# Layer stack of mixers, FFN, mixture-of-experts, SSD with GLA, attention

A Trainium2 kernel in Tile, and a series of changes to it. Each change is traced through the code, then its result is given.

The residual stream `net.x` stays in SBUF as two row tiles of 128 tokens by 1024 channels while six stages update it. Weights arrive as 2048-column `raw` units and are split into high and low `Pair`s, and `mm3` makes each of their products from three TensorE matmuls into PSUM banks of tags "a" to "d", two slots each. Between stages a `Norm` object computes row sums of squares, scales the rows into `xr`, and transposes them into the channel-major `xT` pairs. `Norm2` fuses two consecutive norms: it keeps the gained rows in `x0` and writes the first norm's result back to `net.x` later, in `rest`. Data dependences, except those between two TensorE instructions, which get queue order only, and slot grants are ordered by the semaphores that the framework generates, and `issue_after` adds same-engine issue order.

## The inputs

The reference program's inputs, by name, type and shape:

~~~text
x: float32 [1, 256, 1024]
norm_mix: float32 [2, 1024]
norm_ffn: float32 [2, 1024]
norm_final: float32 [1024]
w_in: float32 [2, 1024, 2560]
conv_w: float32 [2, 3, 512]
lru_conv_w: float32 [2, 4, 512]
lru_conv_b: float32 [2, 512]
lru_wa: float32 [2, 8, 64, 64]
lru_ba: float32 [2, 512]
lru_wx: float32 [2, 8, 64, 64]
lru_bx: float32 [2, 512]
lru_lambda: float32 [2, 512]
w_out: float32 [2, 1024, 1024]
ffn_w_gate: float32 [1, 1024, 3584]
ffn_w_up: float32 [1, 1024, 3584]
ffn_w_down: float32 [1, 3584, 1024]
w_router: float32 [1, 1024, 8]
moe_w_gate: float32 [1, 8, 1024, 3584]
moe_w_up: float32 [1, 8, 1024, 3584]
moe_w_down: float32 [1, 8, 3584, 1024]
even_norm_2: float32 [1, 1024]
even_w_in_2: float32 [1, 1024, 5408]
even_conv_w_2: float32 [1, 4, 1280]
even_conv_b_2: float32 [1, 1280]
even_a_log_2: float32 [1, 16]
even_dt_bias_2: float32 [1, 16]
even_d_skip_2: float32 [1, 16]
even_ssd_norm_2: float32 [1, 1024]
even_gate_w2_2: float32 [1, 16, 512]
even_gate_b_2: float32 [1, 512]
even_gla_norm_2: float32 [1, 128]
even_w_out_2: float32 [1, 2048, 1024]
odd_norm_2: float32 [1, 1024]
odd_w_in_2: float32 [1, 1024, 4096]
odd_w_out_2: float32 [1, 1024, 1024]
final_norm_2: float32 [1024]
~~~

## The kernel

This version passes the check below. Parts that the changes do not touch are left out, as marked.

~~~python
from contextlib import ExitStack
import numpy as np
import concourse.bass as bass
import concourse.tile as tile
from concourse import mybir
from concourse.masks import make_identity
F32 = mybir.dt.float32
F32R = mybir.dt.float32r
BF16 = mybir.dt.bfloat16
I32 = mybir.dt.int32
AF = mybir.ActivationFunctionType
ALU = mybir.AluOpType
AX = mybir.AxisListType
PSUM = bass.MemoryType.PSUM
P = 128
S = 256
D = 1024
FF = 3584
NE = 8
CAP = 128
NJ = FF // 512
EPS = 1e-6
def _units():
    u = []
    def cols(name, key, lead, n0, halves=(0, 1)):
        for kh in halves:
            u.append(((*name, kh), key, lead, "cols", (kh, n0)))
    def rows(name, key, lead, r0):
        u.append((name, key, lead, "rows", r0))
    def mixer(l):
# ... lines 31 to 65 left out
UNITS = _units()
UNIT_AT = {u[0]: n for n, u in enumerate(UNITS)}
# ... lines 68 to 83 left out
_PV = {}
# ... lines 85 to 94 left out
NPV = _pv_layout()
# ... lines 96 to 99 left out
def _pack_small(i):
# ... lines 101 to 121 left out
    gains = np.concatenate(
        [
            i["norm_ffn"][1], i["norm_final"], i["final_norm_2"], np.tile(i["even_gla_norm_2"][0], 8),
# ... lines 125 to 136 left out
class Pair:
    def __init__(self, hi, lo):
        self.hi, self.lo = hi, lo
    def __getitem__(self, at):
        return Pair(self.hi[at], self.lo[at])
class Halves:
    def __init__(self, k, pairs):
        self.k = k // len(pairs)
        self.pairs = [
            Pair(*(t.rearrange("p (k n) -> p k n", k=self.k) for t in (pair.hi, pair.lo))) for pair in pairs
        ]
# ... lines 148 to 150 left out
class Net:
    def __init__(self, ctx, tc, a, out):
        self.tc, self.nc, self.a, self.out = tc, tc.nc, a, out
        nc = self.nc
        self.cp = ctx.enter_context(tc.tile_pool(name="cp", bufs=1))
        self.ps = ctx.enter_context(tc.tile_pool(name="ps", bufs=2, space=PSUM))
        self.n = 0
        self.since, self.behind, self.early = 4, [], []
        self.x = self.cp.tile([P, 2, D], F32, tag="x", name="x")
        self.ident = self.cp.tile([P, P], F32, tag="ident", name="ident")
        make_identity(nc, self.ident)
        self.ones = self.cp.tile([P, P], F32, tag="ones", name="ones")
        nc.gpsimd.memset(self.ones, 1.0)
        self.ones_b = self.cp.tile([P, P], BF16, tag="ones_b", name="ones_b")
        nc.gpsimd.memset(self.ones_b, 1.0)
        self.junk = self.cp.tile([P, 512], F32, tag="junk", name="junk")
        self.mhalf = self.cp.tile([P, 8], F32, tag="mhalf", name="mhalf")
        nc.gpsimd.memset(self.mhalf, -0.5)
    def load_x(self):
# ... lines 170 to 172 left out
        self.pvt = self.cp.tile([P, NPV], F32, tag="pv", name="pv")
        nc.scalar.dma_start(self.pvt, self.a["pv"])
        self.wr = self.cp.tile([P, 8, NE], F32, tag="wr", name="wr")
        nc.scalar.dma_start(self.wr, self.a["wr"])
    def name(self, base):
        self.n += 1
        return f"{base}_{self.n}"
# ... lines 180 to 183 left out
    def unit(self, *key, order=None):
        nc, wp = self.nc, self.wp
        raw = wp.tile([P, 2048], F32, tag="raw", bufs=self.wbufs[0], name=self.name("raw"))
# ... lines 187 to 190 left out
        return self.split(raw, 2048, parts if order else None)
    def after_norm(self, early=False):
        order = ExitStack()
        for ins in self.early if early else self.behind:
            order.enter_context(self.tc.issue_after(ins.ins))
        return order
    def split(self, raw, n, parts=None):
        nc, wp = self.nc, self.wp
        pairs = [
            Pair(*(
                wp.tile([P, D], F32R, tag=tag, bufs=self.wbufs[i], name=self.name(tag))
# ... lines 202 to 213 left out
        return pairs
    def cols(self, *key):
        return [self.unit_view(key + (kh,), 4) for kh in range(2)]
    def unit_view(self, key, k, order=None):
        return Halves(k, self.unit(*key, order=order))
    def w4(self, shape=(4, 256), dtype=F32, base="t"):
        n = int(np.prod(shape))
        t = self.wk.tile([P, n], dtype, tag="w4", bufs=self.w4_bufs, name=self.name(base))
        if len(shape) == 1:
            return t
        names = "abc"[: len(shape)]
        return t.rearrange(
            f"p ({' '.join(names)}) -> p {' '.join(names)}", **{c: s for c, s in zip(names, shape)}
        )
    def bank(self, tag, shape):
        n = int(np.prod(shape))
        t = self.ps.tile([P, n], F32, tag=tag, bufs=2, name=self.name("ps" + tag))
        if len(shape) == 1:
            return t
        names = "abc"[: len(shape)]
        return t.rearrange(
            f"p ({' '.join(names)}) -> p {' '.join(names)}", **{c: s for c, s in zip(names, shape)}
        )
    def to_pair(self, src, pair):
        nc = self.nc
        return [
# ... lines 240 to 242 left out
    def scratch(self, dp):
# ... lines 244 to 246 left out
        self.xd, self.yd = (dp.tile([S + P, D], F32, tag=n, name=n) for n in ("xd", "yd"))
        for d in (self.xd, self.yd):
            nc.gpsimd.dma_start(d[S:], none)
        self.ad = dp.tile([16, S], F32, tag="ad", name="ad")
    def gain(self, row):
        g = self.w4((D,), F32, "gain")
        self.nc.gpsimd.dma_start(g, self.a["gains"][row : row + 1, :].broadcast_to([P, D]))
        return g
    def squares(self, x, halves=(0, 1), s=None):
        if s is None:
            s = self.cp.tile([P, 2], F32, tag="squares", bufs=4, name=self.name("squares"))
        for h in halves:
            self.square = self.nc.scalar.activation(
                self.junk, x[:, 512 * h : 512 * h + 512], AF.Square, accum_out=s[:, h : h + 1]
            )
        return s
    def rstd(self, s):
        nc = self.nc
        r = self.cp.tile([P, 3], F32, tag="rstd", bufs=4, name=self.name("rstd"))
        nc.vector.tensor_scalar(r[:, 0:1], s[:, 0:1], 1.0 / D, EPS, op0=ALU.mult, op1=ALU.add)
        nc.vector.scalar_tensor_tensor(r[:, 1:2], s[:, 1:2], 1.0 / D, r[:, 0:1], op0=ALU.mult, op1=ALU.add)
        return r
    def scaled(self, r):
        self.pow = self.nc.gpsimd.tensor_tensor(out=r[:, 2:3], in0=r[:, 1:2], in1=self.mhalf[:, :1], op=ALU.pow)
        return r[:, 2:3]
    def transposed(self, t, src, out, halves=(0, 1), tags="ab"):
        nc = self.nc
        for kh in halves:
            b = self.bank(tags[kh], (4, P))
            for k in range(4):
                self.turned = nc.tensor.transpose(
                    b[:, k], src[:, (4 * kh + k) * P : (4 * kh + k + 1) * P], self.ident
                )
            last = out(kh, b)
        return last
    def warm(self, n):
        b = self.bank("a", (4, P))
        for _ in range(n):
            self.nc.tensor.matmul(
                b, self.ones_b, self.ones_b.unsqueeze(1).to_broadcast([P, 4, P]), start=True, stop=True
            )
    def into(self, t, xT):
        return lambda kh, b: self.to_pair(b, xT[kh][:, :, t * P : (t + 1) * P])
    def new_xT(self):
        return [Pair(self.w4((4, S), F32R, "xTh"), self.w4((4, S), F32R, "xTl")) for _ in range(2)]
    def mm3(self, out, stat, mov, first, last):
        nc = self.nc
        nc.tensor.matmul(out, stat.hi, mov.hi, start=first, stop=False)
        nc.tensor.matmul(out, stat.hi, mov.lo, start=False, stop=False)
        nc.tensor.matmul(out, stat.lo, mov.hi, start=False, stop=last)
    def proj_cm(self, w, xT, m, out):
        for kh in range(2):
            for k in range(4):
                self.mm3(
                    out, w[kh][:, k, m * P : (m + 1) * P], xT[kh][:, k], kh == 0 and k == 0, kh == 1 and k == 3
                )
    def block_cm(self, key, xT, tags="ab", first=False):
        w = self.cols(*key)
        if first:
            banks = [self.bank("cd"[m % 2], (S,)) for m in range(4)]
            for kh in range(2):
                for m in range(4):
                    for k in range(4):
                        self.mm3(
                            banks[m], w[kh][:, k, m * P : (m + 1) * P], xT[kh][:, k],
                            kh == 0 and k == 0, kh == 1 and k == 3,
                        )
            return banks
        banks = []
        for mp in range(2):
            b = self.bank(tags[mp], (2, S))
            for i in range(2):
                self.proj_cm(w, xT, 2 * mp + i, b[:, i])
            banks.append(b)
        return banks
    def out_proj(self, keys, lhs, scale=None, nxt=None):
        if nxt is not None:
            nxt.load()
# ... lines 325 to 343 left out
    def residual(self, t, banks, scale=None, nxt=None):
        nc = self.nc
        for h in range(2):
            xs = self.x[:, t, h * 512 : (h + 1) * 512]
            if scale is None:
                nc.vector.tensor_tensor(out=xs, in0=banks[h], in1=xs, op=ALU.add)
            else:
                nc.vector.scalar_tensor_tensor(xs, banks[h], scale(t), xs, op0=ALU.mult, op1=ALU.add)
        if nxt is not None:
            nxt.tile(t)
    def softplus(self, v, out, pool):
        nc = self.nc
        p, n = v.shape
        def tmp():
            return pool.tile([P, n], F32, tag=f"sp{n}", bufs=5, name=self.name("sp"))[:p]
# ... lines 359 to 392 left out
    def mixer_params(self):
        nc = self.nc
        lam = self.pvt[:, _PV["lam"][0] : _PV["lam"][0] + 8]
        self.sp2 = self.cp.tile([P, 8], F32, tag="sp2", name="sp2")
        neg = self.cp.tile([P, 8], F32, tag="neglam", name="neglam")
# ... lines 398 to 400 left out
        self.an = self.cp.tile([P, 1], F32, tag="an", name="an")
        nc.scalar.activation(self.an[:16], self.pv("alog")[:16], AF.Exp)
        self.sm4 = self.cp.tile([P, 8], F32, tag="sm4", name="sm4")
        nc.vector.tensor_scalar_mul(self.sm4, self.sp2, -2.0)
        self.hb = self.cp.tile([P, 16], F32, tag="hb", name="hb")
# ... lines 406 to 410 left out
        nc.vector.tensor_scalar_mul(self.hb, self.pvt[:, at : at + 16], 0.5)
    def mixer(self, l, norm, nxt):
        nc = self.nc
        bd = self.w4((D,), F32, "bd")
# ... lines 415 to 493 left out
        self.out_proj(keys, [yb[:, 0:2], yb[:, 2:4], yap[:, 0:2], yap[:, 2:4]], nxt=nxt)
    def ffn(self, norm, nxt):
        nc = self.nc
        xT = norm.xT
# ... lines 498 to 546 left out
    def route(self, logits, r, mp):
        nc, tc = self.nc, self.tc
        lg = mp.tile([P, 2, NE], F32, tag="lg", name="lg")
# ... lines 550 to 553 left out
        def small(shape, name, dt=F32):
            return mp.tile([P, *shape], dt, tag=name, name=name)
# ... lines 556 to 591 left out
        nc.vector.scalar_tensor_tensor(rest, slot, float(CAP), comb, op0=ALU.is_gt, op1=ALU.mult)
        return comb, slot, hot, rest, over
    def overflow(self, norm, rest, flag):
        nc, tc = self.nc, self.tc
        with tc.If(flag > 0):
            xT = [self.w4(base="xT32") for _ in range(2)]
            for t in range(2):
                xr = self.w4((D,), F32, "xr32")
                nc.sync.dma_start(xr, self.xd[t * P : (t + 1) * P])
                self.transposed(
                    t, xr, lambda kh, b: nc.vector.tensor_copy(xT[kh][:, :, t * P : (t + 1) * P], b), tags="cd"
                )
            ahead = self.w4((D,), F32, "ahead")[:, : 2 * NE * NJ].rearrange("p (t n) -> p t n", t=2)
            nc.vector.tensor_copy(
                ahead.rearrange("p t (e j) -> p (t e) j", j=NJ),
                rest.rearrange("p t e -> p (t e)").unsqueeze(2).to_broadcast([P, 2 * NE, NJ]),
            )
            first = UNIT_AT[("mg", 0, 0, 0)]
            def load(at, shape, pick):
                n = int(np.prod(shape))
                r = self.wp.tile([P, 2048], F32, tag="raw", bufs=self.wbufs[0], name=self.name("raw"))[:, :n]
                r = r.rearrange("p (k n) -> p k n", k=shape[0])
                src = self.a["wpack"][bass.ds(at, 1)].rearrange("a p n -> p (a n)")
                nc.sync.dma_start(r, pick(src))
                return r
            with tc.For_i(0, NE * NJ, 1) as j:
                with tc.For_i(0, 2, 1) as n:
                    with tc.For_i(0, 2, 1) as i:
                        at = j * 6 + first
                        raw = [
                            load(at + m, (4, P), lambda s: s.rearrange("p (k n) -> p k n", k=4)[:, :, bass.ds(n * S + i * P, P)])
                            for m in range(4)
                        ]
                        w2 = load(at + 4 + n, (1, D), lambda s: s.rearrange("p (k n) -> p k n", k=2)[:, bass.ds(i, 1)])
                        h = self.w4(base="h32")[:, 0]
                        bg, bu = self.bank("c", (S,)), self.bank("c", (S,))
                        for m, b in ((0, bg), (1, bu)):
                            for k in range(8):
                                nc.tensor.matmul(
                                    b, raw[2 * (k // 4) + m][:, k % 4], xT[k // 4][:, k % 4], start=k == 0, stop=k == 7
                                )
                        nc.scalar.activation(h, bg, AF.Silu)
                        nc.vector.tensor_tensor(out=h, in0=bu, in1=h, op=ALU.mult)
                        for t in range(2):
                            for hf in range(2):
                                cols = slice(512 * hf, 512 * hf + 512)
                                b = self.bank("d", (512,))
                                nc.tensor.matmul(b, h[:, t * P : (t + 1) * P], w2[:, 0, cols], start=True, stop=True)
                                xs = self.x[:, t, cols]
                                nc.vector.scalar_tensor_tensor(xs, b, ahead[:, t, 0:1], xs, op0=ALU.mult, op1=ALU.add)
                shifted = self.w4((D,), F32, "shifted")[:, : 2 * (NE * NJ - 1)].rearrange("p (t n) -> p t n", t=2)
                nc.vector.tensor_copy(shifted, ahead[:, :, 1:])
                nc.vector.tensor_copy(ahead[:, :, : NE * NJ - 1], shifted)
    def one_hot(self, slot, e, mp):
        nc = self.nc
        h = self.w4((8, P), F32, "hot")
        for t in range(2):
            last = nc.vector.tensor_scalar(h[:, t], self.count, slot[:, t, e : e + 1], None, op0=ALU.is_equal)
        if e == 0:
            self.behind = [last]
        return h
    def slot_maps(self, comb, mp):
        nc = self.nc
        self.cols3 = mp.tile([P, 2, NE, 3], F32, tag="cols3", name="cols3")
# ... lines 656 to 662 left out
        self.empty = mp.tile([P, 2], F32, tag="empty", name="empty")
# ... lines 664 to 669 left out
    def slot_map(self, hot, e, mp):
# ... lines 671 to 674 left out
        at = mp.tile([P, 2], F32, tag="at", bufs=2, name=self.name("at"))
        row = mp.tile([P, 1], I32, tag="row", bufs=2, name=self.name("row"))
# ... lines 677 to 686 left out
    def one_hot_T(self, slot, e, mp):
# ... lines 688 to 696 left out
        return hT
    def gather(self, xn, hot, mp, rows=None):
        nc = self.nc
        xg = []
# ... lines 701 to 714 left out
    def moe(self, norm, nxt):
        nc, tc = self.nc, self.tc
        with ExitStack() as ctx:
            mp = ctx.enter_context(tc.tile_pool(name="mp", bufs=1))
# ... lines 719 to 727 left out
            state = {}
            def add_rows(e, po, behind):
                row, weight = maps[e]
                y = self.w4((D,), F32, "y")
# ... lines 732 to 741 left out
            def finish(e, po, hT):
# ... lines 743 to 749 left out
                for t in range(2):
                    for h in range(2):
                        nc.tensor.matmul(banks[t][h], hT[:, t], y.hi[:, h], start=True, stop=False)
                        last = nc.tensor.matmul(banks[t][h], hT[:, t], y.lo[:, h], start=False, stop=True)
                        tc.add_manual_dep(
                            loaded, last.ins.name,
                            mybir.DependencyInfo(mybir.DependencyClass.NoSync, mybir.DependencyReason.DATA),
                            reason="issue order",
                        )
                self.overflow(norm, rest, flag)
                for t in range(2):
                    with tc.issue_after(nxt.scaled0.ins) if t and nxt is not None else ExitStack():
                        self.residual(t, banks[t], lambda t: comb[:, t, e : e + 1])
                    if nxt is not None:
                        nxt.tile(t)
            def down(e, j, hp, po):
                end = (0, 2, 1, 3) if e == NE - 1 and j == NJ - 1 else None
                w2 = [self.unit_view(("md", e, j, n), 2, end) for n in range(2)]
                steps = [(n, k, h) for n in range(2) for k in range(2) for h in range(2)]
                if e == NE - 1 and j == NJ - 1:
                    steps.sort(key=lambda s: s[2])
                for n, k, h in steps:
                    self.mm3(
                        po[h], hp[:, 2 * n + k], w2[n][:, k, h * 512 : (h + 1) * 512],
                        j == 0 and n == 0 and k == 0, j == NJ - 1 and n == 1 and k == 1,
                    )
            prev, rows_of = None, None
# ... lines 777 to 828 left out
    def small_unit(self):
        raw = self.wp.tile([P, 2048], F32, tag="raw", bufs=self.wbufs[0], name=self.name("wsm"))[:, :D]
        self.nc.sync.dma_start(raw, self.a["sm"])
        return Halves(8, self.split(raw, D))
    def block_tm(self, key, xT, t_tags="ab"):
# ... lines 834 to 843 left out
        return banks
    def conv_silu(self, bank, m0, out):
        nc = self.nc
        for i in range(2):
            m = m0 + i
            pm = bank[:, i]
            w = [self.pv("sconv", 10 * tap + m) for tap in range(4)]
            nc.scalar.activation(out[:, i], pm, AF.Identity, bias=self.pv("sconvb", m), scale=w[3])
            for s in range(1, 4):
                nc.vector.scalar_tensor_tensor(
                    out[:, i, s:], pm[:, : S - s], w[3 - s], out[:, i, s:], op0=ALU.mult, op1=ALU.add
                )
        nc.scalar.activation(out, out, AF.Silu)
    def ssd_gla(self, norm, nxt):
        nc, tc = self.nc, self.tc
        with ExitStack() as ctx:
            sp = ctx.enter_context(tc.tile_pool(name="sp", bufs=1))
            xT = norm.xT
            def small(shape, name, dt=F32, p=P):
                return sp.tile([P, *shape], dt, tag=name, name=name)[:p]
            gw2 = small((512,), "gw2")
            nc.gpsimd.dma_start(gw2[32:48], self.a["gw2"])
            vt = [small((D,), f"v{t}") for t in range(2)]
            def values(n):
                w = self.cols("v1", n)
                for t in range(2):
                    b = self.tm_bank(w, xT, t, "ab"[t], norm if n == t == 0 else None)
                    nc.scalar.activation(vt[t][:, 512 * n : 512 * n + 512], b, AF.Copy)
# ... lines 872 to 874 left out
            for k in range(8):
                self.mm3(pd, w[:, k], xT[k // 4][:, k % 4], k == 0, k == 7)
            dtr, dt, dta = (small((S,), n, p=16) for n in ("dtr", "dt", "dta"))
            nc.vector.tensor_scalar_add(dtr, pd[:16], self.pv("dtb")[:16])
            glr = small((S,), "glr")
            nc.vector.tensor_copy(glr[32:48], pd[32:48])
            self.softplus(dtr, dt, sp)
            nc.vector.tensor_scalar(dta, dt, self.an[:16], -1.0, op0=ALU.mult, op1=ALU.mult)
            acs, rest = small((S,), "acs", p=16), small((P,), "rest", p=16)
            nc.vector.tensor_tensor_scan(acs, self.keep128[:16], dta, 0.0, op0=ALU.mult, op1=ALU.add)
            nc.vector.tensor_scalar(rest, acs[:, :P], -1.0, acs[:, P - 1 : P], op0=ALU.mult, op1=ALU.add)
            nc.gpsimd.dma_start(self.ad, acs)
            pt = self.bank("d", (5, 16))
            for n, v in enumerate((acs[:, :P], acs[:, P:], rest, dt[:, :P], dt[:, P:])):
                nc.tensor.transpose(pt[:, n], v, self.ident[:16, :16])
            tok = small((5, 16), "tok")
            nc.vector.tensor_copy(tok, pt)
            norm.rest()
            w = self.unit_view(("bc",), 8)
            pbc = self.bank("a", (2, S))
            for m in range(2):
                for k in range(8):
                    self.mm3(pbc[:, m], w[:, k, m * P : (m + 1) * P], xT[k // 4][:, k % 4], k == 0, k == 7)
            bc = small((2, S), "bc")
            self.conv_silu(pbc, 8, bc)
            cb = [small((384,), f"cb{g}") for g in range(2)]
            for g in range(2):
                pc = self.bank("d", (384,))
                rows = slice(64 * g, 64 * g + 64)
                nc.tensor.matmul(pc[:, :S], bc[rows, 0, :P], bc[rows, 1], start=True, stop=True)
                nc.tensor.matmul(pc[:, S:], bc[rows, 0, P:], bc[rows, 1, P:], start=True, stop=True)
                nc.vector.tensor_tensor(out=cb[g][:, :P], in0=pc[:, :P], in1=self.upper, op=ALU.mult)
                nc.scalar.activation(cb[g][:, P:S], pc[:, P:S], AF.Copy)
                nc.vector.tensor_tensor(out=cb[g][:, S:], in0=pc[:, S:], in1=self.upper, op=ALU.mult)
            xs = [self.w4(base="xs") for _ in range(2)]
            xdt = [self.w4((D,), F32, "xdt") for _ in range(2)]
            for n in range(2):
                pb = self.block_cm(("xs", n), xT)
                for mp in range(2):
                    self.conv_silu(pb[mp], 4 * n + 2 * mp, xs[n][:, 2 * mp : 2 * mp + 2])
                for t in range(2):
                    b = self.bank("d", (4, P))
                    for m in range(4):
                        nc.tensor.transpose(b[:, m], xs[n][:, m, t * P : (t + 1) * P], self.ident)
                    nc.vector.tensor_tensor(
                        out=xdt[t][:, 512 * n : 512 * n + 512].rearrange("p (h e) -> p h e", e=64),
                        in0=b.rearrange("p m (h e) -> p (m h) e", e=64),
                        in1=tok[:, 3 + t, 8 * n : 8 * n + 8].unsqueeze(2).to_broadcast([P, 8, 64]),
                        op=ALU.mult,
                    )
                if n:
                    values(n)
            gl = Gla(self, gw2, glr, sp)
            gl.scale(self.block_cm(("q1", 0), xT), self.block_cm(("k1", 0), xT))
            for m in range(8):
                py = self.bank("d", (S,))
                sums = sp.tile([P, 2, S], F32, tag="sums", bufs=2, name=self.name("sums"))
                nc.gpsimd.dma_start(
                    sums.rearrange("p h s -> p (h s)"),
                    self.ad[2 * m : 2 * m + 2].rearrange("h s -> (h s)").unsqueeze(0).broadcast_to([P, 2 * S]),
                )
                for i in range(2):
                    h = 2 * m + i
                    pa = sums[:, i]
                    mt = sp.tile([P, 3, P], F32, tag="mt", bufs=3, name=self.name("mt"))
# ... lines 940 to 957 left out
            for n in range(2):
                pb = self.block_cm(("z1", n), xT)
                y = Pair(self.w4((4, S), F32R, "yah"), self.w4((4, S), F32R, "yal"))
                for mp in range(2):
                    sl = slice(2 * mp, 2 * mp + 2)
                    sz = sp.tile([P, 2, S], F32, tag="sz", bufs=2, name=self.name("sz"))
# ... lines 964 to 966 left out
                    sq = ssq if n == 0 and mp == 0 else sp.tile([P, 512], F32, tag="sq", bufs=2, name=self.name("sq"))
# ... lines 968 to 993 left out
    def moba(self, norm, nxt):
        nc, tc = self.nc, self.tc
        with ExitStack() as ctx:
            sp = ctx.enter_context(tc.tile_pool(name="ap", bufs=1))
            xT = norm.xT
            v = [self.w4((D,), F32, "v") for _ in range(2)]
            for n in range(2):
                w = self.cols("v2", n)
                for t in range(2):
                    b = self.tm_bank(w, xT, t, "ab"[t], norm if n == t == 0 else None)
                    nc.scalar.activation(v[t][:, 512 * n : 512 * n + 512], b, AF.Copy)
            q, kh, kl = (
                [[sp.tile([P, 4, S], F32R, tag=f"{c}{n}{par}", name=f"{c}{n}{par}") for par in range(2)] for n in range(2)]
                for c in ("q", "kh", "kl")
            )
            half = [slice(0, 64), slice(64, 128)]
            for n in range(2):
                pb = self.block_cm(("q2", n), xT)
                for mp in range(2):
                    sl = slice(2 * mp, 2 * mp + 2)
                    for par in range(2):
                        own, other = half[par], half[1 - par]
                        hi = q[n][par][own, sl]
                        nc.scalar.activation(hi, pb[mp][own], AF.Copy, scale=0.125)
                        nc.vector.scalar_tensor_tensor(
                            q[n][par][other, sl], pb[mp][own], 0.125, hi.bitcast(F32), op0=ALU.mult, op1=ALU.subtract
                        )
            for n in range(2):
                pb = self.block_cm(("k2", n), xT)
                for mp in range(2):
                    sl = slice(2 * mp, 2 * mp + 2)
                    for par in range(2):
                        own, other = half[par], half[1 - par]
                        hi = kh[n][par][own, sl]
                        nc.scalar.activation(hi, pb[mp][own], AF.Copy)
                        nc.scalar.activation(kh[n][par][other, sl], pb[mp][own], AF.Copy)
                        for rows in (own, other):
                            nc.vector.tensor_tensor(
                                out=kl[n][par][rows, sl], in0=pb[mp][own], in1=hi.bitcast(F32), op=ALU.subtract
                            )
            op = []
            for n in range(2):
                wz = self.cols("z2", n)
                y = Pair(self.w4((4, S), F32R, "oh"), self.w4((4, S), F32R, "ol"))
                op.append(y)
                for i in range(4):
                    m = 4 * n + i
                    po = self.bank("b", (S,))
                    for hh in range(2):
                        self.attend(2 * m + hh, q[n][hh][:, i], kh[n][hh][:, i], kl[n][hh][:, i], v, po[half[hh]], sp)
                    pz = self.bank("a", (S,))
                    self.proj_cm(wz, xT, i, pz)
                    sz = sp.tile([P, S], F32, tag="sz", bufs=2, name=self.name("sz"))
                    nc.scalar.activation(sz, pz, AF.Tanh, scale=0.5)
                    nc.vector.scalar_tensor_tensor(sz, sz, 1.0, pz, op0=ALU.add, op1=ALU.mult)
                    nc.vector.scalar_tensor_tensor(sz, po, 0.5, sz, op0=ALU.mult, op1=ALU.mult)
                    self.to_pair(sz, y[:, i])
            self.out_proj([("oo", n) for n in range(4)], [op[n // 2][:, 2 * (n % 2) : 2 * (n % 2) + 2] for n in range(4)],
                          nxt=nxt)
    def attend(self, h, q, kh, kl, v, out, sp):
        nc = self.nc
        b = self.bank("c", (4, P))
        bf = b.rearrange("p a b -> p (a b)")
        for t in range(2):
            for n, k in enumerate((kh, kl)):
                nc.tensor.matmul(bf[:, t * S : (t + 1) * S], q[:, t * P : (t + 1) * P], k, start=n == 0, stop=False)
            nc.tensor.matmul(b[:, 3 * t], self.ident_b, self.never, start=False, stop=True)
        st = sp.tile([P, 6], F32, tag="ast", bufs=4, name=self.name("ast"))
        p = sp.tile([P, 384], F32, tag="p", bufs=3, name=self.name("p"))
        for t, sl, at in ((0, slice(0, P), slice(0, P)), (1, slice(P, 384), slice(S, 512))):
            nc.vector.tensor_reduce(out=st[:, t : t + 1], in_=bf[:, at], op=ALU.max, axis=AX.X, negate=True)
            nc.scalar.activation(p[:, sl], bf[:, at], AF.Exp, bias=st[:, t : t + 1], accum_out=st[:, 2 + t : 3 + t])
        nc.vector.reciprocal(st[:, 4:6], st[:, 2:4])
        for t, sl in ((0, slice(0, P)), (1, slice(P, 384))):
            nc.vector.tensor_scalar_mul(p[:, sl], p[:, sl], st[:, 4 + t : 5 + t])
        pt = self.bank("d", (3, P))
        for n in range(3):
            nc.tensor.transpose(pt[:, n], p[:, n * P : (n + 1) * P], self.ident)
        w = sp.tile([P, 384], F32, tag="pT", bufs=3, name=self.name("pT"))
        nc.vector.tensor_copy(w, pt.rearrange("p a b -> p (a b)"))
        cols = slice(64 * h, 64 * h + 64)
        nc.tensor.matmul(out, v[0][:, cols], w[:, :S], start=True, stop=False)
        nc.tensor.matmul(out[:, P:], v[1][:, cols], w[:, S:], start=False, stop=True)
    def consts(self):
        nc, cp = self.nc, self.cp
        self.count = cp.tile([P, P], F32, tag="count", name="count")
        nc.gpsimd.iota(self.count, pattern=[[1, P]], base=1, channel_multiplier=0, allow_small_or_imprecise_dtypes=True)
        ones = self.ones
        self.lower = cp.tile([P, NE, NE], F32, tag="lower", name="lower")
# ... lines 1083 to 1086 left out
        self.before = cp.tile([P, P], BF16, tag="before", name="before")
# ... lines 1088 to 1091 left out
    def consts2(self, cp):
        nc, ones = self.nc, self.ones
        def select(out, src, pattern, op, base, mult):
            nc.gpsimd.affine_select(
                out=out, in_=src, pattern=pattern, compare_op=op, fill=0.0, base=base, channel_multiplier=mult
            )
        self.upper = cp.tile([P, P], F32, tag="upper", name="upper")
        select(self.upper, ones, [[1, P]], ALU.is_ge, 0, -1)
        self.upper64 = cp.tile([P, 64], F32, tag="upper64", name="upper64")
# ... lines 1101 to 1103 left out
        self.keep64 = cp.tile([P, S], F32, tag="keep64", name="keep64")
        self.keep128 = cp.tile([P, S], F32, tag="keep128", name="keep128")
# ... lines 1106 to 1108 left out
        self.ident_b = cp.tile([P, P], BF16, tag="ident_b", name="ident_b")
        nc.vector.tensor_copy(self.ident_b, self.ident)
        self.never = cp.tile([P, P], BF16, tag="never", name="never")
        nc.gpsimd.memset(self.never, -1e30)
        select(self.never, self.never, [[1, P]], ALU.is_gt, 0, -1)
class Norm:
    def __init__(self, net, row):
        self.net, self.row = net, row
        self.xr = [None] * 2
        self.xT = None
    def load(self):
        self.g = self.net.gain(self.row)
    def scale(self, t):
        net = self.net
        return net.scaled(net.rstd(net.squares(net.x[:, t])))
    def tile(self, t):
        r = self.scale(t)
        self.net.early = []
        self.scaled(t, r)
        if t == 0:
            self.turn(t)
        self.net.since = 4
    def second(self):
        self.turn(1)
        self.net.since = 4
    def scaled(self, t, r, x=None):
        net, nc = self.net, self.net.nc
        x = net.x[:, t] if x is None else x
        if self.xT is None:
            self.xT = net.new_xT()
        xr = self.xr[t] = net.w4((D,), F32, "xr")
        for h in range(2):
            sl = slice(512 * h, 512 * h + 512)
            g = self.g[h] if isinstance(self.g, list) else self.g[:, sl]
            last = nc.vector.scalar_tensor_tensor(xr[:, sl], x[:, sl], r, g, op0=ALU.mult, op1=ALU.mult)
        return last
    def turn(self, t):
        net = self.net
        last = net.transposed(t, self.xr[t], self.write(t))
        if t == 1:
            net.since, net.behind = 0, [*last, net.pow]
    def write(self, t):
        return self.net.into(t, self.xT)
    def all(self):
        for t in range(2):
            self.tile(t)
class Routed(Norm):
    def __init__(self, net, row):
        super().__init__(net, row)
        self.r = [None] * 2
    def tile(self, t):
        net, nc = self.net, self.net.nc
        if t == 0:
            self.xT = [net.w4((8, P), F32, "xT32") for _ in range(2)]
            self.logits = [None] * 2
            net.transposed(t, net.x[:, t], self.write(t))
            self.r[t] = self.scale(t)
            self.scaled(t, self.r[t])
            return
        def logits(n, kh):
            if kh == 0:
                self.logits[n] = net.bank("c", (NE,))
            for k in range(4 * kh, 4 * kh + 4):
                net.routed = nc.tensor.matmul(
                    self.logits[n], self.xT[n][:, k], net.wr[:, k], start=k == 0, stop=k == 7
                )
        with ExitStack() as order:
            after = lambda: order.enter_context(net.tc.issue_after(net.turned.ins))
            net.transposed(t, net.x[:, t], self.write(t), [0])
            after()
            logits(0, 0)
            last = net.transposed(t, net.x[:, t], self.write(t), [1])
            after()
            logits(0, 1)
            for kh in range(2):
                logits(1, kh)
        net.early = []
        xr = self.xr[t] = net.w4((D,), F32, "xr")
        halves = [slice(0, 512), slice(512, 1024)]
        for sl in halves:
            nc.vector.tensor_tensor(out=xr[:, sl], in0=net.x[:, t, sl], in1=self.g[:, sl], op=ALU.mult)
        self.r[t] = self.scale(t)
        with net.tc.issue_after(last.ins):
            for sl in halves:
                last = nc.scalar.activation(xr[:, sl], xr[:, sl], AF.Copy, scale=self.r[t])
        net.since, net.behind = 0, [last]
# ... lines 1195 to 1200 left out
class First(Norm):
    def __init__(self, net, row):
        super().__init__(net, row)
        g = net.w4((D,), F32, "grow")
        net.nc.sync.dma_start(g[:1], net.a["gains"][row : row + 1, :])
        self.g = [net.bank("cd"[h], (512,)) for h in range(2)]
        for h in range(2):
            net.nc.tensor.matmul(self.g[h], net.ones[:1], g[:1, 512 * h : 512 * h + 512], start=True, stop=True)
    def all(self):
        for t in range(2):
            self.scaled(t, self.scale(t))
        for t in range(2):
            self.turn(t)
class Norm2(Norm):
    def __init__(self, net, row0, row):
        super().__init__(net, row)
        self.row0 = row0
        self.r0 = [None] * 2
        self.x0 = [None] * 2
    def load(self):
        self.g0, self.g = self.net.gain(self.row0), self.net.gain(self.row)
        self.sink = self.net.w4((D,), F32, "sink")[:, :512]
    def tile(self, t):
        net, nc = self.net, self.net.nc
        s0, s1 = None, None
        x0 = self.x0[t] = net.w4((D,), F32, "x0")
        for h in range(2):
            sl = slice(512 * h, 512 * h + 512)
            s0 = net.squares(net.x[:, t], [h], s0)
            self.scaled0 = nc.vector.tensor_tensor(out=x0[:, sl], in0=net.x[:, t, sl], in1=self.g0[:, sl], op=ALU.mult)
        s1 = net.squares(x0, [0])
        nc.vector.tensor_tensor_reduce(
            self.sink, x0[:, 512:], x0[:, 512:], 1.0, 0.0, op0=ALU.mult, op1=ALU.add, accum_out=s1[:, 1:2]
        )
        m0 = self.r0[t] = net.rstd(s0)
        b = net.cp.tile([P, 3], F32, tag="both", bufs=2, name=net.name("both"))
        nc.vector.tensor_scalar_mul(m0[:, 0:1], m0[:, 1:2], EPS)
        nc.vector.scalar_tensor_tensor(b[:, 0:1], s1[:, 1:2], 1.0 / D, m0[:, 0:1], op0=ALU.mult, op1=ALU.add)
        small = nc.vector.scalar_tensor_tensor(b[:, 1:2], s1[:, 0:1], 1.0 / D, b[:, 0:1], op0=ALU.mult, op1=ALU.add)
        both = net.scaled(b)
        with net.tc.issue_after(small.ins):
            net.early = [net.square, self.scaled(t, both, x0)]
        if t == 0:
            net.warm(22)
            self.turn(t)
        else:
            net.behind = [*net.early, net.pow]
        net.since = 4
    def rest(self):
        for t in range(2):
            with self.net.after_norm():
                r0 = self.net.scaled(self.r0[t])
                self.net.nc.scalar.activation(self.net.x[:, t], self.x0[t], AF.Copy, scale=r0)
class Final:
    def __init__(self, net, row):
        self.net, self.row = net, row
    def load(self):
        self.g = self.net.gain(self.row)
    def tile(self, t):
        net, nc = self.net, self.net.nc
        y = net.w4((D,), F32, "y")
        r = net.rstd(net.squares(net.x[:, t]))
        for h in range(2):
            sl = slice(512 * h, 512 * h + 512)
            nc.vector.tensor_tensor(out=y[:, sl], in0=net.x[:, t, sl], in1=self.g[:, sl], op=ALU.mult)
        r = net.scaled(r)
        for h in range(2):
            sl = slice(512 * h, 512 * h + 512)
            if h == 0:
                nc.vector.tensor_scalar_mul(y[:, sl], y[:, sl], r)
            else:
                nc.scalar.activation(y[:, sl], y[:, sl], AF.Copy, scale=r)
            (nc.sync, nc.scalar)[h].dma_start(net.out[t, :, sl], y[:, sl])
class Gla:
    def __init__(self, net, gw2, glr, sp):
        self.net, self.sp = net, sp
        nc = net.nc
        zb, ab = net.w4(base="zb"), net.w4(base="ab")
        for mp in range(2):
            b = net.bank("c", (2, S))
            for i in range(2):
                m = 2 * mp + i
                nc.tensor.matmul(b[:, i], gw2[32:48, m * P : (m + 1) * P], glr[32:48], start=True, stop=True)
                nc.scalar.activation(zb[:, m], b[:, i], AF.Identity, bias=net.pv("gateb", m))
        nc.vector.scalar_tensor_tensor(ab, zb, -1.0, zb, op0=ALU.mult, op1=ALU.max)
        nc.scalar.activation(ab, ab, AF.Exp, scale=-1.0)
        nc.scalar.activation(ab, ab, AF.Ln, bias=1.0)
        nc.vector.scalar_tensor_tensor(ab, zb, 0.0, ab, op0=ALU.min, op1=ALU.subtract)
        for m in range(4):
            nc.vector.tensor_tensor_scan(zb[:, m], net.keep64, ab[:, m], 0.0, op0=ALU.mult, op1=ALU.add)
        def chunks(t):
            return t.rearrange("p m (c s) -> p (m c) s", s=64)
        g3 = chunks(zb)
        last = g3[:, :, 63:64]
        self.dec = sp.tile([P, 4, 4], F32, tag="dec", name="dec")
        sc = 1.0 / 16.0
        nc.scalar.activation(self.dec.rearrange("p a b -> p (a b)").unsqueeze(2), last, AF.Exp, scale=sc)
        nc.vector.tensor_tensor(out=chunks(ab), in0=g3, in1=g3[:, :, 32:33].to_broadcast([P, 16, 64]), op=ALU.subtract)
        e1, e2, e3 = net.w4(base="e1"), net.w4(base="e2"), net.w4(base="e3")
        nc.scalar.activation(e1, ab, AF.Exp, scale=sc)
        nc.scalar.activation(e2, ab, AF.Exp, scale=-sc)
        nc.vector.tensor_tensor(out=chunks(e3), in0=g3, in1=last.to_broadcast([P, 16, 64]), op=ALU.subtract)
        nc.scalar.activation(e3, e3, AF.Exp, scale=-sc)
        nc.scalar.activation(zb, zb, AF.Exp, scale=sc)
        self.e = e1, e2, e3, zb
# ... lines 1306 to 1315 left out
    def attend(self, v):
# ... lines 1317 to 1334 left out
        kT = sp.tile([P, 2, 4, P], F32, tag="kT", name="kT")
# ... lines 1336 to 1340 left out
        self.state = [sp.tile([P, 2, 3, P], F32, tag="state", bufs=2, name=net.name("state")) for _ in range(2)]
# ... lines 1342 to 1362 left out
        for t in range(2):
            heads = self.on[t].rearrange("p (a b c) -> p a b c", a=4, b=2)
            for par in range(2):
# ... lines 1366 to 1383 left out
                sq = sp.tile([P, 4, P], F32, tag="osq", bufs=2, name=net.name("osq"))
                nc.scalar.activation(sq, b, AF.Square)
                st = sp.tile([P, 3, 4], F32, tag="ost", bufs=2, name=net.name("ost"))
# ... lines 1387 to 1392 left out
    def gate(self, xT):
# ... lines 1394 to 1397 left out
        for n in range(2):
            pb = net.block_tm(("gb", n), xT)
            for t in range(2):
                sl = slice(512 * n, 512 * n + 512)
                gs = self.sp.tile([P, 512], F32, tag="gs", bufs=2, name=net.name("gs"))
# ... lines 1403 to 1410 left out
STAGES = ("mix0", "ffn", "mix1", "moe", "ssd", "moba")
def emit(tc, a, out, stages=STAGES):
    with ExitStack() as ctx:
        net = Net(ctx, tc, a, out)
        net.wk = ctx.enter_context(tc.tile_pool(name="wk", bufs=1))
# ... lines 1416 to 1433 left out
        dp = ctx.enter_context(tc.tile_pool(name="dp", bufs=1, space=bass.MemoryType.DRAM))
# ... lines 1435 to 1445 left out
        with tc.tile_pool(name="wp1", bufs=1, side="right", reuse_waits="tile") as net.wp:
            net.wbufs = (10, 8, 8)
            run(STAGES[:4])
        with (
            tc.tile_pool(name="wp2", bufs=1, side="right", reuse_waits="tile") as net.wp,
            tc.tile_pool(name="cp2", bufs=1) as cp2,
# ... lines 1452 to 1459 left out
def kernel(**inputs):
# ... lines 1461 to 1464 left out
    a = {
        k: nc.dram_tensor(k, v.shape, mybir.dt.from_np(v.dtype), kind="ExternalInput").ap() for k, v in arrays.items()
    }
    out = nc.dram_tensor("out", (2, P, D), F32, kind="ExternalOutput").ap()
# ... lines 1469 to 1473 left out
~~~

## The check

Each version is built for the chip and then run in the instruction-level simulator with its race detector on. The run must end, and the outputs must be finite and agree with the reference within bounds. A version can fail by a data race (a PSUM bank conflict among them), a semaphore race, a deadlock, NaN or inf, wrong values, a read of memory that it has not written, or a refusal by the build. The simulator fills memory that was never written with NaN and refuses most reads of bytes that still belong to an earlier tile. Tile gives a tile its slot at its first write; tiles of one tag take their slots in the order in which the code first writes them, while other ready work may be reordered; a deadlock over slots is found when the kernel is built.

## Change 1, to the kernel above

~~~diff
--- before.py
+++ after.py
@@ -156,6 +156,7 @@
         self.ps = ctx.enter_context(tc.tile_pool(name="ps", bufs=2, space=PSUM))
         self.n = 0
         self.since, self.behind, self.early = 4, [], []
+        self.held = []
         self.x = self.cp.tile([P, 2, D], F32, tag="x", name="x")
         self.ident = self.cp.tile([P, P], F32, tag="ident", name="ident")
         make_identity(nc, self.ident)
@@ -271,12 +272,14 @@
         return r[:, 2:3]
     def transposed(self, t, src, out, halves=(0, 1), tags="ab"):
         nc = self.nc
+        self.turns = []
         for kh in halves:
             b = self.bank(tags[kh], (4, P))
             for k in range(4):
                 self.turned = nc.tensor.transpose(
                     b[:, k], src[:, (4 * kh + k) * P : (4 * kh + k + 1) * P], self.ident
                 )
+                self.turns.append(self.turned)
             last = out(kh, b)
         return last
     def warm(self, n):
@@ -884,17 +887,17 @@
             nc.vector.tensor_tensor_scan(acs, self.keep128[:16], dta, 0.0, op0=ALU.mult, op1=ALU.add)
             nc.vector.tensor_scalar(rest, acs[:, :P], -1.0, acs[:, P - 1 : P], op0=ALU.mult, op1=ALU.add)
             nc.gpsimd.dma_start(self.ad, acs)
-            pt = self.bank("d", (5, 16))
-            for n, v in enumerate((acs[:, :P], acs[:, P:], rest, dt[:, :P], dt[:, P:])):
-                nc.tensor.transpose(pt[:, n], v, self.ident[:16, :16])
-            tok = small((5, 16), "tok")
-            nc.vector.tensor_copy(tok, pt)
             norm.rest()
             w = self.unit_view(("bc",), 8)
             pbc = self.bank("a", (2, S))
             for m in range(2):
                 for k in range(8):
                     self.mm3(pbc[:, m], w[:, k, m * P : (m + 1) * P], xT[k // 4][:, k % 4], k == 0, k == 7)
+            pt = self.bank("d", (5, 16))
+            for n, v in enumerate((acs[:, :P], acs[:, P:], rest, dt[:, :P], dt[:, P:])):
+                nc.tensor.transpose(pt[:, n], v, self.ident[:16, :16])
+            tok = small((5, 16), "tok")
+            nc.vector.tensor_copy(tok, pt)
             bc = small((2, S), "bc")
             self.conv_silu(pbc, 8, bc)
             cb = [small((384,), f"cb{g}") for g in range(2)]
@@ -908,10 +911,7 @@
                 nc.vector.tensor_tensor(out=cb[g][:, S:], in0=pc[:, S:], in1=self.upper, op=ALU.mult)
             xs = [self.w4(base="xs") for _ in range(2)]
             xdt = [self.w4((D,), F32, "xdt") for _ in range(2)]
-            for n in range(2):
-                pb = self.block_cm(("xs", n), xT)
-                for mp in range(2):
-                    self.conv_silu(pb[mp], 4 * n + 2 * mp, xs[n][:, 2 * mp : 2 * mp + 2])
+            def turned(n):
                 for t in range(2):
                     b = self.bank("d", (4, P))
                     for m in range(4):
@@ -922,8 +922,14 @@
                         in1=tok[:, 3 + t, 8 * n : 8 * n + 8].unsqueeze(2).to_broadcast([P, 8, 64]),
                         op=ALU.mult,
                     )
+            for n in range(2):
+                pb = self.block_cm(("xs", n), xT)
+                for mp in range(2):
+                    self.conv_silu(pb[mp], 4 * n + 2 * mp, xs[n][:, 2 * mp : 2 * mp + 2])
                 if n:
-                    values(n)
+                    turned(0)
+                    values(1)
+                    turned(1)
             gl = Gla(self, gw2, glr, sp)
             gl.scale(self.block_cm(("q1", 0), xT), self.block_cm(("k1", 0), xT))
             for m in range(8):
@@ -1229,7 +1235,7 @@
             s0 = net.squares(net.x[:, t], [h], s0)
             self.scaled0 = nc.vector.tensor_tensor(out=x0[:, sl], in0=net.x[:, t, sl], in1=self.g0[:, sl], op=ALU.mult)
         s1 = net.squares(x0, [0])
-        nc.vector.tensor_tensor_reduce(
+        self.scaled0 = nc.vector.tensor_tensor_reduce(
             self.sink, x0[:, 512:], x0[:, 512:], 1.0, 0.0, op0=ALU.mult, op1=ALU.add, accum_out=s1[:, 1:2]
         )
         m0 = self.r0[t] = net.rstd(s0)
@@ -1241,7 +1247,7 @@
         with net.tc.issue_after(small.ins):
             net.early = [net.square, self.scaled(t, both, x0)]
         if t == 0:
-            net.warm(22)
+            net.warm(20)
             self.turn(t)
         else:
             net.behind = [*net.early, net.pow]
~~~

In `ssd_gla` the change moves the `pt` transposes and `tok` copy behind the `bc` projection and the `xs` transposes behind both `xs` projections, and in `Norm2.tile` it rebinds `scaled0` and shortens `warm`. Two things are to be checked: whether the `w4` slots can be granted in the new first-write order of `xs` and `xdt`, and whether `pt` and `tok` still receive unaltered `acs`, `rest` and `dt`.

`Norm2.tile(1)` first writes `x0[1]` while `g0`, `g`, `sink`, `x0[0]` and four `xT` tiles all have accesses to come, so the kernel already needs nine `w4` slots. The new first-write order is `xs[0]`, `xs[1]`, `xdt[0]`, `xdt[1]`, which with four `xT` tiles makes eight. The `Norm2` tiles are last used inside `tile`, by `turn`, which fills `xT`, or by `norm.rest()`; these are earlier and read none of the four. Every grant can be made, and the second pass writes `xs[1]`, leaving `xs[0]` for `turned(0)`.

`acs`, `rest` and `dt` have a tag of their own in `sp`, each taken once. Between their writers and the moved transposes stand `norm.rest()`, which writes `net.x` and column 2 of `r0`, the unit load, and matmuls into `pbc`. None writes the three tiles. The `tok` copy still precedes `turned`, which reads `tok[:, 3 + t]`, the transposed `dt`.

`scaled0` in tile 0 depends on the first residual, on `g0` and on slots that earlier work frees, not on the second residual, so the second can follow it. Nothing reads `warm`'s bank.

Verdict: it passes the check.

Result: the version passed the check.

## Change 2, to the kernel above

~~~diff
--- before.py
+++ after.py
@@ -601,47 +601,40 @@
                 self.transposed(
                     t, xr, lambda kh, b: nc.vector.tensor_copy(xT[kh][:, :, t * P : (t + 1) * P], b), tags="cd"
                 )
-            ahead = self.w4((D,), F32, "ahead")[:, : 2 * NE * NJ].rearrange("p (t n) -> p t n", t=2)
-            nc.vector.tensor_copy(
-                ahead.rearrange("p t (e j) -> p (t e) j", j=NJ),
-                rest.rearrange("p t e -> p (t e)").unsqueeze(2).to_broadcast([P, 2 * NE, NJ]),
-            )
             first = UNIT_AT[("mg", 0, 0, 0)]
-            def load(at, shape, pick):
-                n = int(np.prod(shape))
-                r = self.wp.tile([P, 2048], F32, tag="raw", bufs=self.wbufs[0], name=self.name("raw"))[:, :n]
-                r = r.rearrange("p (k n) -> p k n", k=shape[0])
-                src = self.a["wpack"][bass.ds(at, 1)].rearrange("a p n -> p (a n)")
-                nc.sync.dma_start(r, pick(src))
-                return r
-            with tc.For_i(0, NE * NJ, 1) as j:
-                with tc.For_i(0, 2, 1) as n:
-                    with tc.For_i(0, 2, 1) as i:
-                        at = j * 6 + first
-                        raw = [
-                            load(at + m, (4, P), lambda s: s.rearrange("p (k n) -> p k n", k=4)[:, :, bass.ds(n * S + i * P, P)])
-                            for m in range(4)
-                        ]
-                        w2 = load(at + 4 + n, (1, D), lambda s: s.rearrange("p (k n) -> p k n", k=2)[:, bass.ds(i, 1)])
-                        h = self.w4(base="h32")[:, 0]
+            with tc.For_i(0, NE, 1) as e:
+                with tc.For_i(0, NJ, 1) as j:
+                    raw = []
+                    for n in range(6):
+                        r = self.wp.tile([P, 2048], F32, tag="raw", bufs=self.wbufs[0], name=self.name("raw"))
+                        at = e * (6 * NJ) + j * 6 + (first + n)
+                        nc.sync.dma_start(r, self.a["wpack"][bass.ds(at, 1)].rearrange("a p n -> p (a n)"))
+                        raw.append(r.rearrange("p (k n) -> p k n", k=4 if n < 4 else 2))
+                    h = self.w4(base="h32")
+                    for m in range(4):
+                        cols = slice(m * P, (m + 1) * P)
                         bg, bu = self.bank("c", (S,)), self.bank("c", (S,))
-                        for m, b in ((0, bg), (1, bu)):
+                        for i, b in ((0, bg), (1, bu)):
                             for k in range(8):
                                 nc.tensor.matmul(
-                                    b, raw[2 * (k // 4) + m][:, k % 4], xT[k // 4][:, k % 4], start=k == 0, stop=k == 7
+                                    b, raw[2 * (k // 4) + i][:, k % 4, cols], xT[k // 4][:, k % 4],
+                                    start=k == 0, stop=k == 7,
                                 )
-                        nc.scalar.activation(h, bg, AF.Silu)
-                        nc.vector.tensor_tensor(out=h, in0=bu, in1=h, op=ALU.mult)
-                        for t in range(2):
-                            for hf in range(2):
-                                cols = slice(512 * hf, 512 * hf + 512)
-                                b = self.bank("d", (512,))
-                                nc.tensor.matmul(b, h[:, t * P : (t + 1) * P], w2[:, 0, cols], start=True, stop=True)
-                                xs = self.x[:, t, cols]
-                                nc.vector.scalar_tensor_tensor(xs, b, ahead[:, t, 0:1], xs, op0=ALU.mult, op1=ALU.add)
-                shifted = self.w4((D,), F32, "shifted")[:, : 2 * (NE * NJ - 1)].rearrange("p (t n) -> p t n", t=2)
-                nc.vector.tensor_copy(shifted, ahead[:, :, 1:])
-                nc.vector.tensor_copy(ahead[:, :, : NE * NJ - 1], shifted)
+                        nc.scalar.activation(h[:, m], bg, AF.Silu)
+                        nc.vector.tensor_tensor(out=h[:, m], in0=bu, in1=h[:, m], op=ALU.mult)
+                    for t in range(2):
+                        for hf in range(2):
+                            cols = slice(512 * hf, 512 * hf + 512)
+                            b = self.bank("d", (512,))
+                            for k in range(4):
+                                nc.tensor.matmul(
+                                    b, h[:, k, t * P : (t + 1) * P], raw[4 + k // 2][:, k % 2, cols],
+                                    start=k == 0, stop=k == 3,
+                                )
+                            xs = self.x[:, t, cols]
+                            nc.vector.scalar_tensor_tensor(xs, b, rest[:, t, 0:1], xs, op0=ALU.mult, op1=ALU.add)
+                for n in range(NE - 1):
+                    nc.vector.tensor_copy(rest[:, :, n : n + 1], rest[:, :, n + 1 : n + 2])
     def one_hot(self, slot, e, mp):
         nc = self.nc
         h = self.w4((8, P), F32, "hot")
@@ -1229,7 +1222,7 @@
             s0 = net.squares(net.x[:, t], [h], s0)
             self.scaled0 = nc.vector.tensor_tensor(out=x0[:, sl], in0=net.x[:, t, sl], in1=self.g0[:, sl], op=ALU.mult)
         s1 = net.squares(x0, [0])
-        nc.vector.tensor_tensor_reduce(
+        self.scaled0 = nc.vector.tensor_tensor_reduce(
             self.sink, x0[:, 512:], x0[:, 512:], 1.0, 0.0, op0=ALU.mult, op1=ALU.add, accum_out=s1[:, 1:2]
         )
         m0 = self.r0[t] = net.rstd(s0)
@@ -1241,7 +1234,7 @@
         with net.tc.issue_after(small.ins):
             net.early = [net.square, self.scaled(t, both, x0)]
         if t == 0:
-            net.warm(22)
+            net.warm(20)
             self.turn(t)
         else:
             net.behind = [*net.early, net.pow]
~~~

The change rewrites the `overflow` loops to run over expert and block with six whole units loaded per pass, shifts `rest` in place of `ahead`, rebinds `scaled0` and shortens `warm`. Two things are to be checked: whether `rest[:, t, 0:1]` holds expert `e`'s weight throughout pass `e`, and whether the unit index and the slices of `raw` and `h` pair the same weights and activations as before.

The scaling line reads `rest[:, t, 0:1]` inside the `j` loop, and the only writes to `rest` in the loops are the seven copies after that loop, still inside the `e` loop. Copy `n` moves column `n + 1` to column `n`, with `n` rising from 0 to 6, so each source column is read before the next copy overwrites it. After `e` passes column 0 holds original column `e`, and it stays fixed for all seven `j` trips. The residual in `finish` reads `comb`, not `rest`.

`NJ` is 7, so `e * (6 * NJ) + j * 6` equals six times the old flat index `7e + j`. Its largest value plus 5 is 335 in both forms. With `m = 2n + i`, the old column start `n * S + i * P` is `m * P`. Gate units remain 0 and 2, up units 1 and 3. `raw[4 + k // 2][:, k % 2]` pairs chunk `k` of `h` with row `k % 2` of unit `4 + k // 2`, as `w2` with `n` and `i` did. Six `raw` tiles fit ten slots. The reduce that `scaled0` now names works on row tile 0, so the second `residual` can still follow it, and nothing reads the bank of `warm`.

Verdict: it passes the check.

Result: the version passed the check.

## Change 3, on top of change 2

~~~diff
--- before.py
+++ after.py
@@ -1222,7 +1222,7 @@
             s0 = net.squares(net.x[:, t], [h], s0)
             self.scaled0 = nc.vector.tensor_tensor(out=x0[:, sl], in0=net.x[:, t, sl], in1=self.g0[:, sl], op=ALU.mult)
         s1 = net.squares(x0, [0])
-        self.scaled0 = nc.vector.tensor_tensor_reduce(
+        nc.vector.tensor_tensor_reduce(
             self.sink, x0[:, 512:], x0[:, 512:], 1.0, 0.0, op0=ALU.mult, op1=ALU.add, accum_out=s1[:, 1:2]
         )
         m0 = self.r0[t] = net.rstd(s0)
@@ -1234,7 +1234,7 @@
         with net.tc.issue_after(small.ins):
             net.early = [net.square, self.scaled(t, both, x0)]
         if t == 0:
-            net.warm(20)
+            net.warm(22)
             self.turn(t)
         else:
             net.behind = [*net.early, net.pow]
~~~

The change makes `scaled0` name the last `x0` multiply again instead of the `tensor_tensor_reduce`, and raises `warm` from 20 to 22 matmuls. Two things are to be checked: whether the second `residual` in `finish` can be issued behind that multiply without a cycle of waits, and whether the bank "a" tile that `warm` fills is released before `turn` needs its slot.

In `finish`, `nxt.tile(0)` is traced before the second `residual`, so `nxt.scaled0` is then tile 0's multiply for `h == 1`. That multiply reads `net.x[:, 0]`, which the first `residual` wrote, and `g0`, and writes `x0[0]`. The second `residual` reads `banks[1]`, `comb` and `net.x[:, 1]`, and no `w4` tile, so no slot that `x0[0]` could wait for depends on it. The edge runs from it back to an instruction whose inputs never lead to it. No circle forms.

`warm` takes one bank "a" tile of 512 fp32 columns, and all 22 matmuls write it from the constant `ones_b`. Nothing reads it, so its release follows the last matmul and no other engine. Tag "a" has two slots, and `turn` takes its "a" tile after `warm` in first-write order. An earlier "a" tile could at most await a `residual`; neither `residual` waits for `warm` or `turn`, as just traced. The slot becomes free, and two more matmuls alter no value that is read.

Verdict: it passes the check.

Result: the version passed the check.

## Change 4, on top of change 2

~~~diff
--- before.py
+++ after.py
@@ -751,10 +751,7 @@
                         )
                 self.overflow(norm, rest, flag)
                 for t in range(2):
-                    with tc.issue_after(nxt.scaled0.ins) if t and nxt is not None else ExitStack():
-                        self.residual(t, banks[t], lambda t: comb[:, t, e : e + 1])
-                    if nxt is not None:
-                        nxt.tile(t)
+                    self.residual(t, banks[t], lambda t: comb[:, t, e : e + 1], nxt)
             def down(e, j, hp, po):
                 end = (0, 2, 1, 3) if e == NE - 1 and j == NJ - 1 else None
                 w2 = [self.unit_view(("md", e, j, n), 2, end) for n in range(2)]
@@ -996,8 +993,7 @@
                     b = self.tm_bank(w, xT, t, "ab"[t], norm if n == t == 0 else None)
                     nc.scalar.activation(v[t][:, 512 * n : 512 * n + 512], b, AF.Copy)
             q, kh, kl = (
-                [[sp.tile([P, 4, S], F32R, tag=f"{c}{n}{par}", name=f"{c}{n}{par}") for par in range(2)] for n in range(2)]
-                for c in ("q", "kh", "kl")
+                [sp.tile([P, 2, 4, S], F32R, tag=f"{c}{n}", name=f"{c}{n}") for n in range(2)] for c in ("q", "kh", "kl")
             )
             half = [slice(0, 64), slice(64, 128)]
             for n in range(2):
@@ -1006,10 +1002,10 @@
                     sl = slice(2 * mp, 2 * mp + 2)
                     for par in range(2):
                         own, other = half[par], half[1 - par]
-                        hi = q[n][par][own, sl]
+                        hi = q[n][own, par, sl]
                         nc.scalar.activation(hi, pb[mp][own], AF.Copy, scale=0.125)
                         nc.vector.scalar_tensor_tensor(
-                            q[n][par][other, sl], pb[mp][own], 0.125, hi.bitcast(F32), op0=ALU.mult, op1=ALU.subtract
+                            q[n][other, par, sl], pb[mp][own], 0.125, hi.bitcast(F32), op0=ALU.mult, op1=ALU.subtract
                         )
             for n in range(2):
                 pb = self.block_cm(("k2", n), xT)
@@ -1017,12 +1013,12 @@
                     sl = slice(2 * mp, 2 * mp + 2)
                     for par in range(2):
                         own, other = half[par], half[1 - par]
-                        hi = kh[n][par][own, sl]
+                        hi = kh[n][own, par, sl]
                         nc.scalar.activation(hi, pb[mp][own], AF.Copy)
-                        nc.scalar.activation(kh[n][par][other, sl], pb[mp][own], AF.Copy)
+                        nc.scalar.activation(kh[n][other, par, sl], pb[mp][own], AF.Copy)
                         for rows in (own, other):
                             nc.vector.tensor_tensor(
-                                out=kl[n][par][rows, sl], in0=pb[mp][own], in1=hi.bitcast(F32), op=ALU.subtract
+                                out=kl[n][rows, par, sl], in0=pb[mp][own], in1=hi.bitcast(F32), op=ALU.subtract
                             )
             op = []
             for n in range(2):
@@ -1033,7 +1029,7 @@
                     m = 4 * n + i
                     po = self.bank("b", (S,))
                     for hh in range(2):
-                        self.attend(2 * m + hh, q[n][hh][:, i], kh[n][hh][:, i], kl[n][hh][:, i], v, po[half[hh]], sp)
+                        self.attend(2 * m + hh, q[n][:, hh, i], kh[n][:, hh, i], kl[n][:, hh, i], v, po[half[hh]], sp)
                     pz = self.bank("a", (S,))
                     self.proj_cm(wz, xT, i, pz)
                     sz = sp.tile([P, S], F32, tag="sz", bufs=2, name=self.name("sz"))
@@ -1124,16 +1120,15 @@
     def second(self):
         self.turn(1)
         self.net.since = 4
-    def scaled(self, t, r, x=None):
+    def scaled(self, t, r):
         net, nc = self.net, self.net.nc
-        x = net.x[:, t] if x is None else x
         if self.xT is None:
             self.xT = net.new_xT()
         xr = self.xr[t] = net.w4((D,), F32, "xr")
         for h in range(2):
             sl = slice(512 * h, 512 * h + 512)
             g = self.g[h] if isinstance(self.g, list) else self.g[:, sl]
-            last = nc.vector.scalar_tensor_tensor(xr[:, sl], x[:, sl], r, g, op0=ALU.mult, op1=ALU.mult)
+            last = nc.vector.scalar_tensor_tensor(xr[:, sl], net.x[:, t, sl], r, g, op0=ALU.mult, op1=ALU.mult)
         return last
     def turn(self, t):
         net = self.net
@@ -1209,41 +1204,34 @@
         super().__init__(net, row)
         self.row0 = row0
         self.r0 = [None] * 2
-        self.x0 = [None] * 2
     def load(self):
         self.g0, self.g = self.net.gain(self.row0), self.net.gain(self.row)
-        self.sink = self.net.w4((D,), F32, "sink")[:, :512]
     def tile(self, t):
         net, nc = self.net, self.net.nc
         s0, s1 = None, None
-        x0 = self.x0[t] = net.w4((D,), F32, "x0")
         for h in range(2):
             sl = slice(512 * h, 512 * h + 512)
             s0 = net.squares(net.x[:, t], [h], s0)
-            self.scaled0 = nc.vector.tensor_tensor(out=x0[:, sl], in0=net.x[:, t, sl], in1=self.g0[:, sl], op=ALU.mult)
-        s1 = net.squares(x0, [0])
-        self.scaled0 = nc.vector.tensor_tensor_reduce(
-            self.sink, x0[:, 512:], x0[:, 512:], 1.0, 0.0, op0=ALU.mult, op1=ALU.add, accum_out=s1[:, 1:2]
-        )
+            nc.vector.tensor_tensor(out=net.x[:, t, sl], in0=net.x[:, t, sl], in1=self.g0[:, sl], op=ALU.mult)
+            s1 = net.squares(net.x[:, t], [h], s1)
         m0 = self.r0[t] = net.rstd(s0)
         b = net.cp.tile([P, 3], F32, tag="both", bufs=2, name=net.name("both"))
+        nc.vector.tensor_tensor(out=b[:, 0:1], in0=s1[:, 0:1], in1=s1[:, 1:2], op=ALU.add)
         nc.vector.tensor_scalar_mul(m0[:, 0:1], m0[:, 1:2], EPS)
-        nc.vector.scalar_tensor_tensor(b[:, 0:1], s1[:, 1:2], 1.0 / D, m0[:, 0:1], op0=ALU.mult, op1=ALU.add)
-        small = nc.vector.scalar_tensor_tensor(b[:, 1:2], s1[:, 0:1], 1.0 / D, b[:, 0:1], op0=ALU.mult, op1=ALU.add)
+        small = nc.vector.tensor_scalar(b[:, 1:2], b[:, 0:1], 1.0 / D, m0[:, 0:1], op0=ALU.mult, op1=ALU.add)
         both = net.scaled(b)
         with net.tc.issue_after(small.ins):
-            net.early = [net.square, self.scaled(t, both, x0)]
+            net.early = [net.square, self.scaled(t, both)]
         if t == 0:
-            net.warm(20)
+            net.warm(26)
             self.turn(t)
-        else:
-            net.behind = [*net.early, net.pow]
         net.since = 4
     def rest(self):
         for t in range(2):
             with self.net.after_norm():
                 r0 = self.net.scaled(self.r0[t])
-                self.net.nc.scalar.activation(self.net.x[:, t], self.x0[t], AF.Copy, scale=r0)
+                xs = self.net.x[:, t]
+                self.net.nc.scalar.activation(xs, xs, AF.Copy, scale=r0)
 class Final:
     def __init__(self, net, row):
         self.net, self.row = net, row
~~~

The change makes `Norm2` apply `g0` in place on `net.x` without `x0` and `sink`, drops the ordering around `residual`, and merges the `q`, `kh` and `kl` tiles over parity. Two things are to be checked: whether every reader of `net.x` sees the stage of scaling it expects until `rest` finishes it, and whether the merged slices address the same halves in the writes and in `attend`.

For each half `h`, `net.squares(net.x[:, t], [h], s0)` reads the raw half, the Vector multiply then overwrites that half with its product by `g0`, and the next `squares` reads the product into `s1`. The three touch the same 512 columns, so the framework orders them by their overlap; the other half is untouched. `b[:, 0:1]` adds both columns of `s1`, and `small` forms that sum over `D` plus `EPS` times `m0[:, 1:2]`. `scaled` reads the gained rows, and `rest`, ordered behind that read, multiplies them by `r0` in place. Column 1 of `m0`, from which `r0` is taken, is never overwritten. The calls in `First` and `Routed` pass only `t` and `r`.

`q`, `kh` and `kl` now have shape `[P, 2, 4, S]`. Writes use `[own, par, sl]` and `[other, par, sl]`, and `attend` receives `[:, hh, i]`: all 128 partitions, parity `hh`, block `i`, where `i` is `2 * mp` plus the bank's index. Six tiles of 8 KiB per partition replace twelve of 4 KiB. Dropping the edge on `residual` removes a constraint only, and nothing reads the bank that `warm` fills.

Verdict: it passes the check.

Result: the version passed the check.

## Change 5, to the kernel above

~~~diff
--- before.py
+++ after.py
@@ -1140,7 +1140,7 @@
         for h in range(2):
             sl = slice(512 * h, 512 * h + 512)
             g = self.g[h] if isinstance(self.g, list) else self.g[:, sl]
-            last = nc.vector.scalar_tensor_tensor(xr[:, sl], x[:, sl], r, g, op0=ALU.mult, op1=ALU.mult)
+            last = nc.vector.scalar_tensor_tensor(xr[:, sl], net.x[:, t, sl], r, g, op0=ALU.mult, op1=ALU.mult)
         return last
     def turn(self, t):
         net = self.net
@@ -1216,18 +1216,28 @@
         super().__init__(net, row)
         self.row0 = row0
         self.r0 = [None] * 2
-        self.x0 = [None] * 2
+        self.small, self.both = [None] * 2, [None] * 2
     def load(self):
         self.g0, self.g = self.net.gain(self.row0), self.net.gain(self.row)
         self.sink = self.net.w4((D,), F32, "sink")[:, :512]
+        self.x0 = [self.net.w4((D,), F32, "x0") for _ in range(2)]
     def tile(self, t):
         net, nc = self.net, self.net.nc
-        s0, s1 = None, None
-        x0 = self.x0[t] = net.w4((D,), F32, "x0")
-        for h in range(2):
+        x, x0 = net.x[:, t], self.x0[t]
+        def gained(h):
             sl = slice(512 * h, 512 * h + 512)
-            s0 = net.squares(net.x[:, t], [h], s0)
-            self.scaled0 = nc.vector.tensor_tensor(out=x0[:, sl], in0=net.x[:, t, sl], in1=self.g0[:, sl], op=ALU.mult)
+            self.scaled0 = nc.vector.tensor_tensor(out=x0[:, sl], in0=x[:, sl], in1=self.g0[:, sl], op=ALU.mult)
+        def rows(t):
+            with net.tc.issue_after(self.small[t].ins):
+                return self.scaled(t, self.both[t], self.x0[t])
+        gained(0)
+        if t == 1:
+            with net.tc.issue_after(self.scaled0.ins):
+                rows(0)
+            net.warm(22)
+            self.turn(0)
+        gained(1)
+        s0 = net.squares(x)
         s1 = net.squares(x0, [0])
         nc.vector.tensor_tensor_reduce(
             self.sink, x0[:, 512:], x0[:, 512:], 1.0, 0.0, op0=ALU.mult, op1=ALU.add, accum_out=s1[:, 1:2]
@@ -1236,14 +1246,12 @@
         b = net.cp.tile([P, 3], F32, tag="both", bufs=2, name=net.name("both"))
         nc.vector.tensor_scalar_mul(m0[:, 0:1], m0[:, 1:2], EPS)
         nc.vector.scalar_tensor_tensor(b[:, 0:1], s1[:, 1:2], 1.0 / D, m0[:, 0:1], op0=ALU.mult, op1=ALU.add)
-        small = nc.vector.scalar_tensor_tensor(b[:, 1:2], s1[:, 0:1], 1.0 / D, b[:, 0:1], op0=ALU.mult, op1=ALU.add)
-        both = net.scaled(b)
-        with net.tc.issue_after(small.ins):
-            net.early = [net.square, self.scaled(t, both, x0)]
-        if t == 0:
-            net.warm(22)
-            self.turn(t)
-        else:
+        self.small[t] = nc.vector.scalar_tensor_tensor(
+            b[:, 1:2], s1[:, 0:1], 1.0 / D, b[:, 0:1], op0=ALU.mult, op1=ALU.add
+        )
+        self.both[t] = net.scaled(b)
+        if t == 1:
+            net.early = [net.square, rows(1)]
             net.behind = [*net.early, net.pow]
         net.since = 4
     def rest(self):
~~~

The change allocates both `x0` tiles in `Norm2.load`, defers row tile 0's scaling and transposes into `tile(1)`, and edits the source operand in `Norm.scaled`. Two things are to be checked: whether the rows that `scaled` multiplies for `Norm2` carry the gain `g0`, and whether the `issue_after` edges around `rows(0)` and the new `w4` first-write order leave every instruction able to issue.

`rows(t)` calls `self.scaled(t, self.both[t], self.x0[t])`. Inside `scaled` the argument is bound by `x = net.x[:, t] if x is None else x`, but the edited line multiplies `net.x[:, t, sl]`, so the bound `x` is never used. For `First` and `Routed`, which pass no `x`, nothing differs. For `Norm2`, `gained` puts the product with `g0` into `x0` only, and `net.x[:, t]` still holds the residual sum.

Meanwhile `both` comes from `s1`, the squares of `x0`. Hence `xr` becomes `x * both * g` instead of `x * g0 * both * g`: a normaliser of gained rows is applied to ungained ones. `turn` carries these rows into `xT`, which the `ssd_gla` projections read, while `rest` writes `x0 * r0` to `net.x`. The two paths agree only where `g0` is 1.

The edges around `rows(0)` lead back to tile 1's first multiply and to `small[0]`, both traced earlier, and neither needs `rows(0)`. In `Norm2` no more than nine `w4` tiles are needed at once, as before, since `xr[0]` can be read out before `xT[1]` is first written. All instructions issue, so the stages end with finite data, and `out` is wrong.

Verdict: it gives wrong values.

Result: the version gave wrong values.

~~~text
output 0 (1, 256, 1024): relative error 2.698e-01 (under 2e-2 is asked for); farthest at (0, 100, 909): -5.51605224609375 for 1.892539620399475
~~~
